# Hybrid attention block with gated output projection, residual and row normalisation

A Trainium2 kernel in Tile, and a series of changes to it. Each change is traced through the code, then its result is given.

The kernel projects the input with split-precision matmuls, runs two kinds of attention over grid and band windows, and multiplies the gated result by an output matrix in a seven-product block scheme. In `final`, TensorE accumulates the products in PSUM banks taken from the tags `"pj"` (2 slots), `"s"` (4) and `"t"` (2), and VectorE's `add` folds each bank into the residual rows `xrs[t]`. Calls with `whole=True` also run `bn_stats` into `stats[t]`; `begin` and `finish` then aggregate and normalise a row tile, while tile 3 is closed by `norm_last`. Tile supplies the semaphores and gives each bank a slot at its first write, and `tc.manual_schedule()` is entered so that the work follows the order of the code.

## The inputs

The reference program's inputs, by name, type and shape:

~~~text
x: float32 [1, 1024, 1024]
w_in: float32 [1, 1024, 3328]
rel_pos_bias: float32 [1, 8, 15, 31]
sink_logits: float32 [1, 8]
w_out: float32 [1, 1024, 1024]
ln_gain: float32 [1, 1024]
ln_bias: float32 [1, 1024]
~~~

## The kernel

This version passes the check below. Parts that the changes do not touch are left out, as marked.

~~~python
from contextlib import ExitStack
import concourse.bass as bass
import concourse.tile as tile
from concourse import mybir
from concourse.masks import make_identity
F32 = mybir.dt.float32
F32R = mybir.dt.float32r
F16 = mybir.dt.float16
I32 = mybir.dt.int32
BF16 = mybir.dt.bfloat16
AF = mybir.ActivationFunctionType
ALU = mybir.AluOpType
S = 1024
D = 1024
HD = 64
GW = 64
ROWS = 16
KT = D // 128
ALPHA = 2.0 ** 0.25
EPS = 1e-5
NEG = -1e30
PSCALE = 2.0 ** 14
MSCALE = 2.0 ** -46
QSCALE = 2.0 ** -15
LTT, LPP, BH, ND, NA, NX, F1 = 1, 6, 9, 1, 1, 8, 0.2
NSPLIT, NP = 6, 2
ORDER = ["zb0", "z0", "kb", "zb1", "qb0", "z1", "qb1", "zb2", "qb2", "k0", "qb3", "zb3", "q0", "k1", "q1",
         "k2", "q2", "k3", "q3", "z2", "z3"]
NPRO = 6
NS = 21 - NPRO
NR = 5
FILL = ORDER[NPRO:]
FILL_AT = [0, 8, 17, 25, 33, 41, 49, 57, 66, 74, 82, 90, 98, 106, 113, 121, 123, 125, 126.5, 128, 130, 133, 136]
HEAD_N = [9, 9, 6, 9, 9, 12, 12]
ZTAG = {"z3": "zv", "zb3": "zc", "z2": "zs", "zb1": "zd", "zb2": "ze"}
KO = (2, 3, 4, 5, 6, 7, 0, 1)
X1_AT = ((0,), (1,), (2,), (3, 4), (5,), (6, 7), (), ())
VA_AT = 50
VA_STEP = (0, 1, 1)
ZP = ((4, 5), (6, 7), (0, 1), (2, 3))
NSCAN, SCAN_LD = 4, (2, 3, 5, 7, 9, 11, 13, 16, 19, 22, 25, 28)
SCAN = (2, 3, 1, 0)
M_AT = [45, 50, 56, 87, 95, 104]
M_KEYS = (("A11", 0), ("A12", 0)), (("A22", 0), ("S3", 0)), (("S1", 0), ("S2", 0), ("S4", 0)), \
    (("A11", 1), ("A12", 1)), (("A22", 1), ("S3", 1)), (("S1", 1), ("S2", 1), ("S4", 1))
B_KEYS = [("B22", 2), ("B11", 0), ("B21", 0), ("B11", 1), ("B21", 1), ("B22", 0), ("B22", 1),
          ("B11", 2), ("B21", 2), ("B22", 3), ("B11", 3), ("B21", 3)]
B_LD = [60, 70, 72, 76, 78, 80, 88, 90, 92, 94, 98, 103]
B_AT = [68, 76, 78, 80, 82, 84, 90, 111, 112, 113, 118, 119]
T_KEYS = [("T1", 2), ("T1", 3), ("T2", 2), ("T2", 3), ("T3", 2), ("T3", 3), ("T4", 2), ("T4", 3)]
T_SUM = ((0, 1, 0), (1, 3, 1), (3, 3, 0), (2, 2, 3))
T_SLOT = {"T1": 0, "T3": 1, "T4": 2, "T2": 3}
T_AT, LAST = 122, range(129, 145)
T_GO = 24
POOL_Q, DVE_ADD, DVE_OWN = 2, range(112, 124), 1.1
M2_AT, M3_AT = 113, 122
LATE = 4 * 24 + LPP + 7
WORK = {"act": 0.55, "dve": 0.63, "pool": 1.2}
STEP = (1.88, 1.5, 1.2)
ROOM = {"act": 0.35, "dve": 0.5, "pool": 0.0}
WP = 256
BWIN = (0, 256, 624, 880)
VE = HD + 1
ROPE_PERM = list(range(0, 16)) + list(range(32, 48)) + list(range(16, 32)) + list(range(48, 64))
SWAP = list(range(16, 32)) + list(range(0, 16))
def hybrid_block(ctx, tc, xT, x, wt, wv, wo, bias, sink, gain, lbias, cos, sin, bmask, out):
    nc = tc.nc
    PS = bass.MemoryType.PSUM
    const = ctx.enter_context(tc.tile_pool(name="const", bufs=1))
    big = ctx.enter_context(tc.tile_pool(name="big", bufs=8))
    wp = ctx.enter_context(tc.tile_pool(name="wp", bufs=3))
    zp = ctx.enter_context(tc.tile_pool(name="zp", bufs=1))
    dram = ctx.enter_context(tc.tile_pool(name="dram", bufs=1, space=bass.MemoryType.DRAM))
    ps2 = ctx.enter_context(tc.tile_pool(name="ps2", bufs=2, space=PS))
    ps1 = ctx.enter_context(tc.tile_pool(name="ps1", bufs=1, space=PS))
    def bank(tag):
        bufs = {"pj": 2, "s": 4, "t": 2}[tag]
        return (ps1 if bufs == 1 else ps2).tile([128, 512], F32, tag=tag, name=f"ps_{tag}", bufs=bufs)
    vd = dram.tile([4, GW, ROWS, 4 * VE], F16, name="vd")
    td = dram.tile([2, 128, 4, 1024], F16, name="td")
    tf = dram.tile([2, 128, 4, 512], F32, name="tf")
    taken = [0]
    def big_tile(name, shape=(128, 2, 512), dt=F32R):
        n = taken[0]
        taken[0] += 1
        tag = "big" if n < 8 or 16 <= n < 24 or n >= 32 + NS else "big2"
        return big.tile(list(shape), dt, tag=tag, name=name)
# ... lines 88 to 93 left out
    def zslot(name, tag="z"):
        return zp.tile([128, S], F32, tag=tag, name=name, bufs=3 if tag == "z" else 1)
    identf = const.tile([128, 128], F32, name="identf")
    make_identity(nc, identf)
    vb = zp.tile([128, 8, 2, 2, HD], F16, tag="zv", name="vb", bufs=1)
    vsc = const.tile([128, 1], F32, name="vsc")
    vrs = const.tile([128, 1], F32, name="vrs")
    zc = const.tile([128, 3], F32, name="zc")
    zi = const.tile([128, 2], F32, name="zi")
    mc = const.tile([128, 1], F32, name="mc")
    wom = const.tile([128, 16], F32, name="wom")
    wog = const.tile([128, 1], F32, name="wog")
    wos = const.tile([128, 1], F32, name="wos")
    wsn = const.tile([128, 1], F32, name="wsn")
    yc = const.tile([128, 1], F32, name="yc")
    invt = const.tile([128, 2], F32, name="invt")
    NT = len(ORDER)
    unit = const.tile([128, 2], F32, name="unit")
    runit = const.tile([128, 2], F32, name="runit")
    xrs, xsc, wvs = unit[:, 0:1], runit[:, 0:1], runit[:, 1:2]
    vdq = const.tile([128, 1], F32, name="vdq")
    NW = NPRO + 1
    wm = const.tile([128, 2 * NPRO + NS], F32, name="wm")
    wg = const.tile([128, NW], F32, name="wg")
    wsc = const.tile([128, NW], F32, name="wsc")
    inv = const.tile([128, NW], F32, name="inv")
    sg = const.tile([128, 3], F32, name="sg")
    rsg = const.tile([128, 1], F32, name="rsg")
    junk = zp.tile([128, 2048], BF16, tag="ze", name="junk", bufs=1)
    warm = const.tile([128, 128], F16, name="warm")
    nc.vector.memset(warm, 0.0)
    ones = const.tile([128, 128], BF16, name="ones")
    nc.vector.memset(ones, 2.0 ** -13)
    bm = const.tile([128, 320], F32, name="bm")
    sk = const.tile([128, 4], F32, name="sk")
    nsk = const.tile([128, 4], F32, name="nsk")
    raws, parts, tiles = {}, {}, {}
    def q_tile(name):
        return tiles["kq"].tile([128, 2 * S], F16, tag="qs", name=name, bufs=2)
    def stk():
        return tiles["kq"].tile([128, S], F16, tag="ks", name="ks", bufs=8)
    ENG = ("act", "dve", "pool", "sp", "any")
    queues = {e: [] for e in ENG}
    clock = {"step": None}
    class Op:
        def __init__(self, eng, fn, deps, prio, cost=None):
            self.eng, self.fn, self.deps, self.step = eng, fn, [d for d in deps if d is not None], None
            self.cost = cost or WORK.get(eng, 0)
            self.prio, self.born, self.lag, self.fin = prio, clock["step"], 2 if eng == "sp" else 0, 0.0
            self.wait = 0
        def emit(self, eng=None):
            if self.eng == "any":
                self.eng = eng or min(self.cost, key=lambda e: due[e] + self.cost[e])
                self.cost = self.cost[self.eng]
                self.fn(self.eng)
# ... lines 149 to 164 left out
    def at_step(i):
        return STEP[0] * i - (STEP[0] - STEP[1]) * max(0, i - 121) - (STEP[1] - STEP[2]) * max(0, i - 128)
    def book(eng, work):
        if clock["step"] is not None:
            due[eng] = max(due[eng], at_step(clock["step"]))
        due[eng] += work
    def free_at(eng, room):
        return due[eng] < at_step(clock["step"] + 1) - room
    def pop(eng, n, top=1, same=False):
        q = queues[eng]
        ready = [op for op in q if op.prio <= top and all(
            d.step is not None and d.step + d.lag < clock["step"] + (same and op.prio == 0 and d.eng == "act")
            and (eng != "sp" or d.fin + 1.0 < at_step(clock["step"]))
            and (eng != "act" or d.eng != "pool" or d.fin < at_step(clock["step"])) for d in op.deps)]
        for op in sorted(ready, key=lambda op: op.prio)[:n]:
            q.remove(op)
            op.emit()
    def fill_in(eng):
        now = at_step(clock["step"])
        if eng == "pool" and sum(op.prio <= 1 for op in queues["pool"]) > POOL_Q:
            return
        ready = [op for e in (eng, "any") for op in queues[e] if op.prio > 1 and (e == eng or eng in op.cost)
                 and (eng != "dve" or clock["step"] in DVE_ADD or clock["step"] in LAST or op.cost["pool" if "pool" in op.cost else "act"] != SUM["pool"]) and all(
            d.step is not None and d.step + max(d.lag, op.wait) < clock["step"] + (d.eng == eng) and (d.eng == eng or d.fin < now)
            for d in op.deps)]
        if ready:
# ... lines 191 to 193 left out
    def need(*ops):
        for op in ops:
            if op.step is None:
                need(*op.deps)
                [q for q in queues.values() if op in q][0].remove(op)
                op.emit()
    NH = 2 * len(ORDER)
    NL = NH - 2 * NR
    def w_load(m):
        if m < NL:
            raw = wp.tile([128, 4, 128], F32, tag="wr", name=f"wr{m}", bufs=5)
            nc.sync.dma_start(raw, wt[m // 2, m % 2])
            raws[m] = raw
    def w_split(m):
        if m >= NH:
            return
        def hi():
            h = wp.tile([128, 4, 128], F16, tag="wh", name=f"wh{m}", bufs=4)
            l = wp.tile([128, 4, 128], F16, tag="wl", name=f"wl{m}", bufs=4)
            parts[m] = (h, l)
            nc.scalar.activation(h, raws[m], AF.Copy, scale=scale)
        def lo():
            h, l = parts[m]
            raw = raws.pop(m)
            nc.gpsimd.tensor_scalar(raw, raw, scale, 1.0, op0=ALU.mult, op1=ALU.mult)
            nc.gpsimd.tensor_sub(l, raw, h)
# ... lines 220 to 227 left out
    def w_scan(m):
        nc.scalar.activation(junk[:, :512], raws[m].rearrange("p k c -> p (k c)"), AF.Abs, accum_out=wm[:, m:m + 1])
    def w_scale(n):
        g, v = wg[:, n:n + 1], inv[:, n:n + 1]
        c, m = (2 * n, 2) if n < NPRO else (2 * NPRO, NS)
        ps = bank("t")
        nc.tensor.matmul(ps[:, :m], ones, wm.bitcast(BF16)[:, 2 * c + 1:2 * (c + m):2], start=True, stop=True)
        nc.vector.tensor_reduce(g, ps[:, :m], axis=mybir.AxisListType.X, op=ALU.add if n < NPRO else ALU.max)
# ... lines 236 to 264 left out
    def split_hl(h, l, src, scaled, eng):
        def hi():
            if scaled:
                nc.scalar.activation(h(), src, AF.Copy, scale=QSCALE)
            else:
                nc.scalar.copy(h(), src)
        def lo():
            if scaled:
                nc.vector.scalar_tensor_tensor(l(), src, QSCALE, h(), op0=ALU.mult, op1=ALU.subtract)
            else:
                (nc.gpsimd if eng == "pool" else nc.vector).tensor_sub(l(), src, h())
        return hi, lo
    def place(t, a, half, by_col):
        if not by_col:
            return t[a, 512 * half:512 * half + 512]
        return t[a].rearrange("p (c r) -> p c r", r=ROWS)[:, :, 8 * half:8 * half + 8]
    def taken_from(src, a, by_col):
        return src[a].rearrange("p (r c) -> p c r", c=GW) if by_col else src[a]
    def split_q(p, half, src, dep=None):
        col = dep is None
        def at_q(j, a):
            t = own("q", p, j)
            if col:
                return place(t, a, half, True)
            return t[a].rearrange("p (b h c) -> p b h c", h=2, c=64)[:, 8 * half:8 * half + 8, j, :]
# ... lines 290 to 292 left out
        for j in range(2):
            a, o = slice(64 * j, 64 * j + 64), slice(64 - 64 * j, 128 - 64 * j)
            hi, lo = split_hl(lambda j=j, a=a: at_q(j, a), lambda j=j, o=o: at_q(j, o),
                              taken_from(src, a, True) if col else src[a].rearrange("p (b c) -> p b c", c=64),
# ... lines 297 to 302 left out
    def split_k(p, half, src, dep=None):
# ... lines 304 to 307 left out
        for j in range(2):
            a, o = slice(64 * j, 64 * j + 64), slice(64 - 64 * j, 128 - 64 * j)
            hi, lo = split_hl(lambda j=j, a=a: place(own("kh", p, j), a, half, col),
                              lambda j=j, a=a: place(own("kl", p, j), a, half, col),
                              taken_from(src, a, col), dep is None, eng)
            def dup_(w, j=j, a=a, o=o):
                t = own(w, p, j)
                nc.gpsimd.tensor_copy(place(t, o, half, col), place(t, a, half, col))
# ... lines 316 to 323 left out
    def rope(ps, half):
        live = clock["step"] is not None
        sl = slice(512 * half, 512 * half + 512)
        eng, mul = ("pool", nc.gpsimd) if live else ("dve", nc.vector)
        raw = tiles["kq"].tile([128, 1024], F32, tag="va", name="rp_raw", bufs=6)[:, :512]
        sw = tiles["kq"].tile([128, 1024], F32, tag="va", name="rp_sw", bufs=6)[:, :512]
# ... lines 330 to 335 left out
    def evac(name, half, ps):
        sl = slice(512 * half, 512 * half + 512)
        kind = name.rstrip("0123")
        p = int(name[-1]) if name[-1].isdigit() else 0
# ... lines 340 to 363 left out
    def z_col(e):
        i = 0 if e in (4, 0, 5) else 1 if e == 1 else 2
        return zc[:, i:i + 1]
    groups = []
    def new_group():
        if len(groups) >= 2:
            need(*groups[-2])
        return bank("pj")
    def project(name):
        n = ORDER.index(name)
        w_split(2 * n + 2)
        for half in range(2):
            ps = new_group()
            for k in range(KT):
# ... lines 378 to 388 left out
                for i, (a, b) in enumerate(((h, x16h), (h, x16l), (l, x16h))):
                    mv = b[half, k]
                    nc.tensor.matmul(ps, a[:, k % 4, :], mv,
                                     start=(k == 0 and i == 0), stop=(k == KT - 1 and i == 2))
                    if not (k == KT - 1 and i == 2):
# ... lines 394 to 397 left out
    def run_to(c):
        while ran[0] < c:
            pump(1)
            ran[0] += 1
            for fn in events.pop(ran[0], ()):
                fn()
    def pump(n):
        while n > 0 and fill:
            try:
                next(fill[0])
                n -= 1
            except StopIteration:
                fill.pop(0)
    ordered = ExitStack()
    with ExitStack() as vctx:
        vp = vctx.enter_context(tc.tile_pool(name="vp", bufs=2))
        vw = vctx.enter_context(tc.tile_pool(name="vw", bufs=1))
        wvh, wvl = [], []
        wvm = vw.tile([128, KT], F32, name="wvm")
        ps = bank("t")
        for _ in range(26):
            nc.tensor.matmul(ps[:, :128], warm, warm, start=True, stop=True)
        wraw, xraw, nst = {}, {}, [0]
        def wv_stage(k):
            nst[0] += 1
            return vp.tile([128, 640], F32, tag=("wvr", "vt")[(nst[0] - 1) // 3 % 2], name="wvraw", bufs=3)
        def load_x(half, k, cuts=(0, 512)):
            raw = xraw[k] = vp.tile([128, 512], F32, tag="xr", name="xraw", bufs=4)
# ... lines 426 to 428 left out
            for a, b in zip(cuts, cuts[1:]):
                (nc.scalar.copy if len(cuts) == 2 else nc.vector.tensor_copy)(xh[half, k][:, a:b], raw[:, a:b])
                yield
            for a, b in zip(cuts, cuts[1:]):
                nc.vector.tensor_sub(xl[half, k][:, a:b], raw[:, a:b], xh[half, k][:, a:b].bitcast(F32))
                yield
        def load_wv(k, cuts=(0, 640)):
# ... lines 436 to 439 left out
            h = vw.tile([128, 640], F32R, tag=f"wvh{k}", name=f"wvh{k}")
            l = vw.tile([128, 640], F32R, tag=f"wvl{k}", name=f"wvl{k}")
            wvh.append(h)
            wvl.append(l)
            for a, b in zip(cuts, cuts[1:]):
                nc.scalar.copy(h[:, a:b], raw[:, a:b])
                yield
            for a, b in zip(cuts, cuts[1:]):
                (nc.gpsimd if k >= 6 else nc.vector).tensor_sub(l[:, a:b], raw[:, a:b], h[:, a:b].bitcast(F32))
                yield
        def first_tiles():
            xr = vp.tile([128, 512], F32, tag="xr", name="xraw", bufs=4)
            wr = wv_stage(0)
            h = vw.tile([128, 640], F32R, tag="wvh0", name="wvh0")
            l = vw.tile([128, 640], F32R, tag="wvl0", name="wvl0")
# ... lines 455 to 462 left out
            for a in range(2):
                xs, ws = slice(256 * a, 256 * a + 256), slice(320 * a, 320 * a + 320)
                nc.scalar.copy(h[:, ws], wr[:, ws])
                nc.vector.tensor_copy(xa[:, xs], xr[:, xs])
                nc.vector.tensor_sub(xb[:, xs], xr[:, xs], xa[:, xs].bitcast(F32))
                nc.vector.tensor_sub(l[:, ws], wr[:, ws], h[:, ws].bitcast(F32))
        def wv_sum(k):
            nc.scalar.activation(junk[:, :640], wvh[k].bitcast(F32), AF.Abs, accum_out=wvm[:, k:k + 1])
        def interleave(*gens):
            gens = list(gens)
            while gens:
                gens = [g for g in gens if next(g, g) is not g]
        def v_mms(ps, t, a, k, passes=(0, 1, 2)):
            ts = slice(128 * (t % 4), 128 * (t % 4) + 128)
            cs = slice(320 * a, 320 * a + 320)
            for i in passes:
                if t < 4:
# ... lines 480 to 486 left out
        AXX = mybir.AxisListType.X
        xm = const.tile([128, 16], F32, name="xm")
        def x_max(half, k):
            i = 8 * half + k
            nc.vector.tensor_reduce(xm[:, i:i + 1], xh[half, k] if half else xh[half, k].bitcast(F32), axis=AXX, op=ALU.max,
                                    apply_absolute_value=True)
        def x1_load(k):
            nc.sync.dma_start(xh[1, k], xT[1, k])
        least = vw.tile([32, 2], F32, name="least")
        nc.gpsimd.memset(least[:, 0:1], 2.0 ** -16)
        nc.gpsimd.memset(least[:, 1:2], 2.0 ** -30)
        def scales():
            g2 = vw.tile([128, 2], F32, name="g2")
            ta, tb = (vw.tile([128, 2, 32], F32, name=f"t{n}") for n in "ab")
            m4 = vw.tile([32, 2, 4], F32, name="m4")
# ... lines 502 to 516 left out
        def wv_again(k):
            wraw[k] = wv_stage(k)
            nc.sync.dma_start(wraw[k], wv[k])
        def wv_hi(k):
            nc.scalar.activation(wv16[k][0], wraw[k], AF.Copy, scale=wvs)
        def wv_lo(k):
            h, l = wv16[k]
            nc.vector.scalar_tensor_tensor(l, wraw.pop(k), wvs, h, op0=ALU.mult, op1=ALU.subtract)
            if k in (2, 3):
                wv_again(k - 2)
        def x0_again(k):
            xraw[k] = vp.tile([128, 512], F32, tag="xr", name="xraw2", bufs=4)
            nc.sync.dma_start(xraw[k], xT[0, k])
# ... lines 530 to 542 left out
        def t_load():
            for n in range(4):
                t = vw.tile([128, 640], F32, tag=f"wv{'hl'[n % 2]}{n // 2}", name="wot")
                wot[n] = t[:, :512]
                nc.sync.dma_start(wot[n], wo[3, :, n])
        def t_add(o, a, b):
            nc.gpsimd.tensor_sub(wot[o], wot[a], wot[b])
        def t_store():
            for n in range(4):
                nc.sync.dma_start(tf[1, :, n], wot[n])
        v32 = [vw.tile([128, 640], F32, name=f"v32_{t}") for t in range(8)]
        vm = vw.tile([128, 8], F32, name="vm")
        def v_out(ps, t, a, eng="act"):
            cs = slice(320 * a, 320 * a + 320)
            if t >= 4:
                nc.scalar.activation(v32[t][:, cs], ps[:, :320], AF.Copy, scale=vdq)
            else:
                (nc.scalar.copy if eng == "act" else nc.vector.tensor_copy)(v32[t][:, cs], ps[:, :320])
        def v_max(t):
            nc.vector.tensor_reduce(vm[:, t:t + 1], v32[t], axis=AXX, op=ALU.max, apply_absolute_value=True)
        tags = ("pj", "pj", "s", "s", "t", "t", "s", "s")
        banks = [bank(t) for t in tags]
        ordered.enter_context(tc.manual_schedule())
        first_tiles()
        interleave(load_x(0, 1), load_wv(1))
        for k in range(KT):
# ... lines 569 to 578 left out
            for j in X1_AT[k - 1] if 0 < k < 6 else ():
                x_max(1, j)
            if k < 5 or k == 6:
                interleave(*gens)
            for a in range(2):
# ... lines 584 to 596 left out
        def ahead(i):
            if i < KT:
                k = KO[i]
                wv_hi(k)
                x16_part(1, k)
                wv_lo(k)
# ... lines 603 to 611 left out
        nc.vector.tensor_mul(vdq, unit[:, 0:1], unit[:, 1:2])
        part = {i: bank(tags[i]) for i in (0, 1, 2, 3, 6, 7)}
        for i, k in enumerate(KO):
            ahead(i + 3)
# ... lines 616 to 628 left out
        def sum_load(i):
            if i < NS:
                sums[i] = big_tile(f"ws{i}", (128, 2, 4, 128), F32)
                nc.sync.dma_start(sums[i], wt[NPRO + i].rearrange("h p k c -> p h k c"))
# ... lines 633 to 638 left out
        for a in range(2):
            ps = bank(tags[4 + a])
            for k in KO:
                v_mms(ps, 6, a, k)
# ... lines 643 to 654 left out
        def table_load(nm, src, tag):
            tiles[nm] = zslot(nm, tag)
            nc.sync.dma_start(tiles[nm], src)
        vg = vw.tile([128, 1], F32, name="vg")
        def v_scale():
            nc.vector.tensor_reduce(vg, vm, axis=AXX, op=ALU.max)
            ps = bank("s")
            nc.tensor.transpose(ps[:, :128], vg.to_broadcast([128, 128]), identf)
            nc.vector.tensor_reduce(vg, ps[:, :128], axis=AXX, op=ALU.max)
# ... lines 664 to 669 left out
        def v_part(t):
# ... lines 671 to 678 left out
            if t < 8:
                vt = vp.tile([128, 10, 2, VE], F16, tag=("vt", "wvr")[t % 2], name=f"vt{t}", bufs=3)
# ... lines 681 to 694 left out
        def at(c, fn, *a):
            events.setdefault(c, []).append(lambda: fn(*a))
# ... lines 697 to 709 left out
    rawp = ctx.enter_context(tc.tile_pool(name="rawp", bufs=1, reuse_waits="tile"))
    actx = ExitStack()
    tiles["kq"] = ctx.enter_context(tc.tile_pool(name="kq", bufs=4, reuse_waits="tile"))
    ap = actx.enter_context(tc.tile_pool(name="ap", bufs=3, reuse_waits="tile"))
    tiles["ap"] = ap
    def wo_scale():
        ps = bank("t")
        nc.tensor.matmul(ps[:, :16], ones, wom.bitcast(BF16)[:, 1::2], start=True, stop=True)
        nc.vector.tensor_reduce(wog, ps[:, :16], axis=mybir.AxisListType.X, op=ALU.max)
# ... lines 719 to 725 left out
    def big_ap(shape, dt, name):
        return tiles["kq"].tile(shape, dt, tag="va", name=name, bufs=6)
    def gather_v(p):
        t = va[p] = big_ap([128, 8, 4 * VE], F16, f"va{p}")
        bulk["last"] = bulk["step"]
        nc.sync.dma_start(t, vd[p].rearrange("(k c) r e -> (c r) k e", k=8))
# ... lines 732 to 740 left out
    split = [ap.tile([128, 768], F16, name=f"split{i}", bufs=1) for i in range(NSPLIT)]
    sns = [ap.tile([128, 388], F32, name=f"sn{i}", bufs=1) for i in range(2)]
    for t in split:
        nc.gpsimd.memset(t, 0.0)
    LD = 7
# ... lines 746 to 748 left out
    def b_span(u):
        b = 8 * u[2] + u[3]
        edge = b < 2 or b > 13
        return b, 64 * max(b - 2, 0), edge
    def used(u):
        if u[0] == "b":
            b, lo, edge = b_span(u)
            if not edge:
                return lo % 128, lo % 128 + 320
        return 0, geom(u)[0] if u[0] == "a" else 128 * geom(u)[1]
# ... lines 759 to 776 left out
    def stage_qk(u):
        g, p, j, t = u
        n, _m = geom(u)
        ps = bank("s")
        lo = max(t - 1, 0) * 128
        if g == "a":
# ... lines 783 to 810 left out
        nm = ap.tile([128, 1], F32, tag="nm", name="nm", bufs=6)
# ... lines 812 to 817 left out
    def stage_exp(u):
        c = used(u)
        c = slice(c[0], c[1] + (u[0] == "b"))
        book("act", 0.2 + 0.0008 * (c.stop - c.start) + (0.2 if u[0] == "b" else 0))
        sn, nm = st.pop((u, "sn")), st.pop((u, "nm"))
        pt = st.pop((u, "ps"))
        k = units.index(u) % 4
        if k == 0 and u[0] == "b":
            st[units.index(u) // 4, "sm"] = ap.tile([128, 4], F32, tag="sm", name="sm", bufs=4)
# ... lines 827 to 829 left out
    def stage_tr(u):
        n, m = geom(u)
        pt = st.pop((u, "p"))
        hl = split[units.index(u) % NSPLIT]
        c = slice(*used(u))
        book("act", 0.06 + 0.00086 * (c.stop - c.start))
        book("dve", 0.07 + 0.00108 * (c.stop - c.start))
# ... lines 837 to 846 left out
        tr = ap.tile([128, 6, 128], F16, tag="tr", name="tr", bufs=BH)
        nc.sync.dma_start(tr[:, :2 * m, :], hl[:, s:s + 256 * m], transpose=True)
        st[u, "tr"] = tr
    def quad(q):
        g, p, j, t = units[4 * q]
        return g, p, j, t // 4
    def stage_pv(q):
        ps = st[q, "o"] = bank("t")
        for m in range(4):
            u = units[4 * q + m]
# ... lines 857 to 861 left out
            for i in range(c):
                k = (max(t - 1, 0) if g == "a" else b_span(u)[1] // 128) + i
                d = slice(0, min(128, n - 128 * i)) if g == "a" else slice(0, 128)
                if g == "a":
                    v = [va[p][d, k, VE * (2 * j + e):VE * (2 * j + e) + (VE, HD)[e]] for e in range(2)]
# ... lines 867 to 872 left out
    def stage_on(q):
        g, p, j, h = quad(q)
        ps = st.pop((q, "o"))
        ri = ap.tile([128, 4], F32, tag="ri", name="ri", bufs=4)
# ... lines 877 to 882 left out
        if j == 0:
            on[g, p, h] = ap.tile([128, 8, HD], F32, tag="on", name="on", bufs=2)
# ... lines 885 to 887 left out
    def stage_z(n):
        for _ in range(n if st.get("z") else 0):
            ps, k, h, e, m = st["z"].pop(0)
            o = ps.rearrange("p (b h c) -> p b h c", h=2, c=64)
            r = slice(64 * e, 64 * e + 64)
            z = zt[k][r, 512 * h:512 * h + 512].rearrange("p (b m c) -> p b m c", m=2, c=64)[:, :, m]
            book("dve", 0.42)
            nc.vector.scalar_tensor_tensor(z, o[64 * m:64 * m + 64, :, e], z_col(k)[r], z, op0=ALU.mult, op1=ALU.mult)
    def stage_ot(q):
# ... lines 897 to 901 left out
        need(*stk_ops.get(f"zb{p}" if g == "b" else f"z{p}", ()))
        ps = bank("t")
        book("dve", 0.67 if g == "a" else 0)
        o = on.pop((g, p, h))
# ... lines 906 to 914 left out
    junk2 = rawp.tile([128, 2, 512], F16, tag="hl", name="junk2", bufs=2)[:, 0].bitcast(BF16)
    wor = rawp.tile([128, 4, 512], F32, tag="raw", name="wor")
    scans = []
    def wo_load(i, b, *deps):
        load_ops["wor", i, b] = enq("sp", lambda: nc.sync.dma_start(wor[:, b], wo[i, :, b]), *deps)
    def wo_scan(i, b):
        def scan(eng):
            m = wom[:, 4 * i + b:4 * i + b + 1]
            if eng == "act":
                nc.scalar.activation(junk2, wor[:, b], AF.Abs, accum_out=m)
            else:
                nc.vector.tensor_reduce(m, wor[:, b], axis=mybir.AxisListType.X, op=ALU.add, apply_absolute_value=True)
        scans.append(enq("any", scan, load_ops["wor", i, b], prio=1.9,
                         cost={"act": 0.85, "dve": 0.68} if (clock["step"] or 0) > 4 else {"act": 0.85}))
    for n in range(NSCAN):
        at(190 + 6 * n, wo_load, SCAN[n // 4], n % 4)
        at(222 + 8 * n, wo_scan, SCAN[n // 4], n % 4)
    def wo_add(o, a, b):
        nc.gpsimd.tensor_sub(wor[:, o], wor[:, a], wor[:, b])
# ... lines 934 to 939 left out
    FILL_N = [48] * len(FILL) + HEAD_N
# ... lines 941 to 949 left out
    ZL, ZH = slice(0, 512), slice(512, S)
    on_eng = {"dve": nc.vector, "pool": nc.gpsimd}
    SUM, LOW = {"dve": 1.0, "pool": 1.2}, {"dve": 1.0, "pool": 1.85}
    def pair_of(t, *keys):
        for n, key in enumerate(keys):
            part[key] = t[:, n, 0, :], t[:, n, 1, :]
    def in_place(z, sl, key):
        t = z[:, sl].bitcast(F16)
        part[key] = t[:, :512], t[:, 512:]
    def lo_of(l, raw, c, h, eng):
        if eng == "dve":
            nc.vector.scalar_tensor_tensor(l, raw, c, h, op0=ALU.mult, op1=ALU.subtract)
        else:
            nc.gpsimd.tensor_scalar(raw, raw, c, 1.0, op0=ALU.mult, op1=ALU.mult)
            nc.gpsimd.tensor_sub(l, raw, h)
    def t_prep(i):
        hl = {}
        def combine(o, a, b):
            return enq("any", lambda eng: on_eng[eng].tensor_sub(wor[:, o], wor[:, a], wor[:, b]),
                       *(t_sums[-1:] or [load_ops["wor", i, b] for b in range(4)]), prio=2, cost=SUM)
        def hi(n):
            hl[n] = rawp.tile([128, 2, 512], F16, tag="hl", name=f"wohl{i}{n}", bufs=2)
            nc.scalar.activation(hl[n][:, 0], wor[:, n], AF.Copy, scale=wsn)
        def store(n):
            nc.sync.dma_start(td[i, :, n], hl[n].rearrange("p h c -> p (h c)"))
# ... lines 975 to 983 left out
    def t_soon(n):
        def load():
            t = big_tile(f"T{n}", (128, 2, 2, 512), F16)
            nc.sync.dma_start(t.rearrange("p i h c -> p i (h c)"), td[:2, :, n].rearrange("i p c -> p i c"))
            pair_of(t, *[(("T1", "T3", "T4", "T2")[n], i) for i in range(2)])
        load_ops["T", n] = enq("sp", load, *t_ops)
    t_raw, t_tile, t_fin = {}, {}, {}
    def t_late_load(n, *deps):
        key, i = T_KEYS[n]
        def load():
            t_raw[n] = wp.tile([128, 512], F32, tag="wr", name=f"tl{n}", bufs=5)
            nc.sync.dma_start(t_raw[n], tf[i - 2, :, T_SLOT[key]])
        load_ops["tl", n] = enq("sp", load, *deps)
    def t_late(n, low=LOW):
        key = T_KEYS[n]
        def hi():
            if key not in part:
                pair_of(big_ap([128, 2, 2, 512], F16, f"tp{n}"), *T_KEYS[n:n + 2])
            nc.scalar.activation(part[key][0], t_raw[n], AF.Copy, scale=wsn)
# ... lines 1003 to 1006 left out
    def x_soon(t):
        def load():
            xr_[t] = big_tile(f"xr{t}", (128, D), F32)
            nc.sync.dma_start(xr_[t], x[t])
        enq("sp", load)
    def b_load(n, *deps):
        key, i = B_KEYS[n]
        b = ("B11", "B12", "B21", "B22").index(key)
        def load():
            b_raw[n] = wp.tile([128, 512], F32, tag="wr", name=f"wob{n}", bufs=5)
            nc.sync.dma_start(b_raw[n], wo[i, :, b])
# ... lines 1018 to 1020 left out
        def hi():
            b_home(n)
            nc.scalar.activation(part[key][0], b_raw[n], AF.Copy, scale=wsn)
# ... lines 1024 to 1040 left out
    def b_home(n):
# ... lines 1042 to 1044 left out
        if key in (("B11", 0), ("B21", 0), ("B11", 1), ("B21", 1)):
            pair_of(rawp.tile([128, 4, 2, 512], F16, tag="raw", name="wo0"), *B_KEYS[n:n + 4])
        elif key in (("B11", 2), ("B11", 3)):
            pair_of(b_tile[n], *B_KEYS[n:n + 2])
        elif key in (("B22", 0), ("B22", 1)):
            pair_of(rawp.tile([128, 1, 2, 512], F16, tag="hl", name=f"wo{n}", bufs=2), key)
# ... lines 1051 to 1054 left out
    def m_split(key, src, *deps, prio=2, home=None, low=SUM):
        def hi():
            if home:
                home()
            nc.scalar.copy(part[key][0], src)
        o = enq("act", hi, *deps, prio=prio, cost=0.65)
        done[key] = [enq("any", lambda eng: on_eng[eng].tensor_sub(part[key][1], src, part[key][0]), o, prio=prio, cost=low)]
        return o, done[key][0]
    m_done = {}
    def m_queue(r):
        t = big_tile(f"m{r}", (128, 2, 2, 512), F16)
        pair_of(t, *M_KEYS[r][:2])
        m_sums(M_KEYS[r])
# ... lines 1068 to 1089 left out
    def m_home(key, i):
# ... lines 1091 to 1095 left out
        else:
            t = tiles["kq"].tile([128, 2, 512], F16, tag="ks", name=f"{key}_{i}", bufs=8)
        part[key, i] = t[:, 0], t[:, 1]
    def s_pair():
        if ("S1", 2) not in part:
            pair_of(zslot("s12").bitcast(F16).rearrange("p (i h c) -> p i h c", i=2, h=2), ("S1", 2), ("S2", 2))
# ... lines 1102 to 1106 left out
            def home(key=key):
                m_home(key, i)
            m_split((key, i), z, prio=1.7, home=home)
    LT, LP = LTT, LPP
    LO = LP + 4
    Q30 = LP + 3 + 4 * (len(units) // 4 - 2)
    NU = len(units)
    TERMS = {name: [(a, b, n) for n in range(4)] for name, a, b in (
        ("q1", "A11", "B11"), ("q2", "A12", "B21"), ("q3", "S4", "B22"), ("p4", "A22", "T4"), ("q5", "S1", "T1"),
        ("q6", "S2", "T2"), ("q7", "S3", "T3"))}
    def prod(name, t, ps, es=None, c=(0, 512)):
        o, w = c
        cs = slice(o, o + w)
        terms = TERMS[name]
        fresh = name in ("q1", "q2", "q5") or c != (0, 512)
        for e in range(len(terms)) if es is None else es:
            a, b, i = terms[e]
# ... lines 1124 to 1130 left out
    def out_head(ts, es, tag, name="q1"):
        for t in ts:
            if tag == "pj":
                obank[name, t] = new_group()
                groups.append([])
            elif tag is not None:
                obank[name, t] = bank(tag)
        for e in es:
            for t in ts:
                yield from prod(name, t, obank[name, t], [e])
    def final():
        actx.close()
        fp = ctx.enter_context(tc.tile_pool(name="fp", bufs=2, reuse_waits="tile"))
        eps = fp.tile([128, 1], F32, name="eps", bufs=1)
        nc.vector.memset(eps, EPS)
        nident = fp.tile([128, 128], F32, name="nident", bufs=1)
        nc.vector.tensor_scalar_mul(nident, identf, -1.0)
        xrs, stats = xr_, {}
        def x_load(t):
            xrs[t] = fp.tile([128, D], F32, tag="xr", name="xr", bufs=5)
            nc.sync.dma_start(xrs[t], x[t])
        def x_scale(t):
            nc.scalar.activation(xrs[t], xrs[t], AF.Copy, scale=ALPHA)
        def add(t, a, ps, c=(0, 512), whole=False):
            o, w = c
            xv = xrs[t][:, 512 * a + o:512 * a + o + w]
            nc.vector.scalar_tensor_tensor(xv, ps[:, o:o + w], yc, xv, op0=ALU.mult, op1=ALU.add)
            finish()
            if whole:
                bn(t, a, c)
        def bn(t, a, c):
            o, w = c
            if t not in stats:
                stats[t] = fp.tile([128, 8, 6], F32, name=f"stats{t}", bufs=1)
            b = 128 if t == 3 else 512
            for i in range(w // b):
                n = (512 * a + o) // b + i
                nc.vector.bn_stats(stats[t][:, n, :], xrs[t][:, b * n:b * n + b])
        def row_stats(t):
            mv = fp.tile([128, 2], F32, tag="mv", name="mv")
            nc.vector.bn_aggr(mv, stats[t][:, :8 if t == 3 else 2, :])
            sd = fp.tile([128, 1], F32, tag="sd", name="sd")
            nc.scalar.activation(sd, mv[:, 1:2], AF.Sqrt, bias=eps)
            return mv, sd
        def row_scale(mv, sd):
            rstd = fp.tile([128, 1], F32, tag="rstd", name="rstd")
            nc.vector.reciprocal(rstd, sd)
            nmr = fp.tile([128, 1], F32, tag="nmr", name="nmr")
            nc.vector.tensor_scalar(nmr, mv[:, 0:1], rstd, -1.0, op0=ALU.mult, op1=ALU.mult)
            return rstd, nmr
        HP, HQ, H1 = slice(0, 384), slice(384, 512), slice(512, 1024)
        def norm_ahead(t):
            nc.gpsimd.tensor_mul(xrs[t][:, HP], xrs[t][:, HP], gb[:, HP])
        def norm_last(t):
            ts = slice(128 * t, 128 * t + 128)
            xr, pn = xrs[t], bank("t")
            for _ in range(40):
                nc.tensor.matmul(gq[:, :128], warm, warm, start=True, stop=True)
            nc.tensor.matmul(pn[:, HP], identf, xr[:, HP], start=True, stop=False)
            dm, ds = (fp.tile([128, 128], F32, name=n, bufs=1) for n in ("dm", "ds"))
            mv = fp.tile([128, 2], F32, tag="mv", name="mv")
            nc.vector.bn_aggr(mv, stats[t])
            sd = fp.tile([128, 1], F32, tag="sd", name="sd")
            nc.scalar.activation(dm, nident, AF.Copy, scale=mv[:, 0:1])
            nc.scalar.activation(sd, mv[:, 1:2], AF.Sqrt, bias=eps)
            nc.scalar.activation(ds, identf, AF.Copy, scale=sd)
            rstd = fp.tile([128, 1], F32, tag="rstd", name="rstd")
            nc.tensor.matmul(pn[:, HP], dm, gb[:, HP], start=False, stop=False)
            nc.tensor.matmul(pn[:, HP], ds, bb[:, HP], start=False, stop=True)
            halves = (H1, gp, bp), (HQ, gq[:, 128:256], gq[:, 256:384])
            for h, g, _ in halves:
                nc.vector.scalar_tensor_tensor(xr[:, h], xr[:, h], mv[:, 0:1], g, op0=ALU.subtract, op1=ALU.mult)
                if h is H1:
                    nc.vector.reciprocal(rstd, sd)
            for h, _, o in halves:
                nc.vector.scalar_tensor_tensor(xr[:, h], xr[:, h], rstd, o, op0=ALU.mult, op1=ALU.add)
                if h is H1:
                    nc.sync.dma_start(out[ts, h], xr[:, h])
            nc.scalar.activation(xr[:, HP], pn[:, HP], AF.Copy, scale=rstd)
            nc.sync.dma_start(out[ts, HQ], xr[:, HQ])
            nc.scalar.dma_start(out[ts, HP], xr[:, HP])
        begun = []
        def begin(t):
            begun.append((t, *row_stats(t)))
        def finish():
            while begun:
                norm(*begun.pop())
        def norm(t, *st_):
            ts = slice(128 * t, 128 * t + 128)
            xr, ha, hb = xrs[t], slice(512, 1024), slice(0, 512)
            mv, sd = st_ or row_stats(t)
            rstd, nmr = row_scale(mv, sd)
            both = t in (0, 4, 7)
            h = slice(0, 1024) if both else hb
            nc.scalar.activation(xr[:, h], xr[:, h], AF.Identity, bias=nmr, scale=rstd)
            if not both:
                nc.vector.scalar_tensor_tensor(xr[:, ha], xr[:, ha], mv[:, 0:1], gp, op0=ALU.subtract, op1=ALU.mult)
                nc.vector.scalar_tensor_tensor(xr[:, ha], xr[:, ha], rstd, bp, op0=ALU.mult, op1=ALU.add)
                nc.sync.dma_start(out[ts, ha], xr[:, ha])
            for h in (ha, hb) if both else (hb,):
                norm_half(t, h)
        def norm_half(t, h):
            xr = xrs[t]
            nc.gpsimd.tensor_mul(xr[:, h], xr[:, h], gb[:, h])
            nc.gpsimd.tensor_add(xr[:, h], xr[:, h], bb[:, h])
            nc.sync.dma_start(out[128 * t:128 * t + 128, h], xr[:, h])
        x_load(5)
        x_load(2)
        x_scale(0)
        a, b = ([obank.get((name, t)) for t in range(4)] for name in ("q2", "q1"))
        m_last(lambda: add(0, 0, b[0]))
        x_load(6)
        gb, bb = big_tile("gb", (128, D), F32), zslot("bb")
        nc.sync.dma_start(gb, gain.partition_broadcast(128))
        nc.sync.dma_start(bb, lbias.partition_broadcast(128))
        for t in (3, 7):
            x_load(t)
# ... lines 1248 to 1252 left out
        def run(name, t, ps, *args):
            list(prod(name, t, ps, *args))
            return ps
        def q5(t):
            cb.append(run("q5", t, bank("t")))
            add(4 + t, 1, cb[t])
        def q6(t):
            run("q6", t, b[t])
            add(t, 1, b[t])
        def q7(t):
            run("q7", t, b[t])
            add(4 + t, 1, b[t], whole=True)
        def q3(t):
            run("q3", t, cb[t])
            add(t, 1, cb[t], whole=True)
            begin(t)
            if t > 1:
                finish()
        def p4(t):
            run("p4", t, b[t])
            add(4 + t, 0, b[t], whole=True)
            begin(4 + t)
            if t > 1:
                finish()
        def q2(t, *es):
            a[t] = a[t] or bank("pj" if t == 3 else "s")
            run("q2", t, a[t], *es)
        def c11(t):
            add(t, 0, a[t], whole=True)
        cb = [run("q5", t, bank("t"), range(3)) for t in range(2)]
        q2(0, (3,))
        q2(1, (3,))
        q6(0)
        for t in range(2):
            run("q5", t, cb[t], (3,))
            add(4 + t, 1, cb[t])
        add(1, 0, b[1])
        c11(0)
        q7(0)
        c11(1)
        x_scale(2)
        q3(0)
        x_scale(6)
        add(2, 0, b[2])
        q6(1)
        p4(0)
        gp, bp = bank("pj"), bank("s")
        nc.scalar.copy(gp, gb[:, H1])
        nc.scalar.copy(bp, bb[:, H1])
        q5(2)
        q7(1)
        x_scale(3)
        q3(1)
        add(3, 0, b[3])
        q6(2)
        p4(1)
        x_scale(7)
        q2(2)
        q7(2)
        c11(2)
        gq = bank("s")
        nc.scalar.copy(gq[:, 128:256], gb[:, HQ])
        nc.scalar.copy(gq[:, 256:384], bb[:, HQ])
        q5(3)
        add(3, 1, cb[3])
        q6(3)
        q3(2)
        q7(3)
        p4(2)
        p4(3)
        q2(3)
        c11(3)
        norm_ahead(3)
        for c, tag in ((0, 256), "t"), ((256, 128), "s"), ((384, 128), "t"):
            add(3, 1, run("q3", 3, bank(tag), None, c), c, whole=True)
        norm_last(3)
    def m_last(between):
        z, za = zt[ZP[3][1]], zt[ZP[3][0]]
        need(*done["S3", 3])
        for key in ("A12", "A22", "S1", "S2", "S4"):
            m_home(key, 3)
        def hi(key, src):
            nc.scalar.copy(part[key, 3][0], src)
        def lo(eng, key, src):
            eng.tensor_sub(part[key, 3][1], src, part[key, 3][0])
# ... lines 1338 to 1350 left out
        lo(nc.gpsimd, "S1", za[:, ZH])
    fill.extend((out_head((0,), range(3), "pj"), out_head((1,), range(3), "pj"), out_head((0, 1), (3,), None),
                 out_head((0,), range(3), "s", "q2"), out_head((1,), range(3), "s", "q2"),
                 out_head((2,), range(4), "s"), out_head((3,), range(4), "s")))
# ... lines 1355 to 1367 left out
    for i in range(-LD, NU + LO):
# ... lines 1369 to 1455 left out
        held = [op.prio for op in queues["act"] if op.prio <= 1]
        pop("act", NA if 0 in held or i < 105 and len(held) < 5 else 2)
        pop("pool", NP)
        for eng in ("pool", "act", "dve")[:3 if i in DVE_ADD or i in LAST or len(scans) and i <= T_GO + 8 else 2]:
            for _ in range(2):
                if free_at(eng, ROOM[eng]):
# ... lines 1462 to 1468 left out
def _host(inputs):
# ... lines 1470 to 1511 left out
    sg = np.tile(np.repeat([-1.0, 1.0], 16), 2)
    arr["cos"] = np.tile(c[f], (2, 1)).astype(np.float32)
    arr["sin"] = np.tile(s[f] * sg[:, None], (2, 1)).astype(np.float32)
# ... lines 1515 to 1517 left out
_NAMES = ["xT", "x", "wt", "wv", "wo", "bias", "sink", "gain", "lbias", "cos", "sin", "bmask"]
def kernel(**inputs):
# ... lines 1520 to 1524 left out
    for name in _NAMES:
        a = host[name]
        arrays[f"in_{name}"] = a
        args.append(nc.dram_tensor(f"in_{name}", a.shape, mybir.dt.from_np(a.dtype), kind="ExternalInput").ap())
    o = nc.dram_tensor("out_0", (1024, 1024), F32, kind="ExternalOutput").ap()
# ... lines 1530 to 1534 left out
~~~

## The check

Each version is built for the chip and then run in the instruction-level simulator with its race detector on. The run must end, and the outputs must be finite and agree with the reference within bounds. A version can fail by a data race (a PSUM bank conflict among them), a semaphore race, a deadlock, NaN or inf, wrong values, a read of memory that it has not written, or a refusal by the build. The simulator fills memory that was never written with NaN and refuses most reads of bytes that still belong to an earlier tile. Tile gives a tile its slot at its first write; tiles of one tag take their slots in the order in which the code first writes them, while other ready work may be reordered; a deadlock over slots is found when the kernel is built.

## Change 1, to the kernel above

~~~diff
--- before.py
+++ after.py
@@ -1162,7 +1162,7 @@
             o, w = c
             if t not in stats:
                 stats[t] = fp.tile([128, 8, 6], F32, name=f"stats{t}", bufs=1)
-            b = 128 if t == 3 else 512
+            b = 128 if t == 7 else 512
             for i in range(w // b):
                 n = (512 * a + o) // b + i
                 nc.vector.bn_stats(stats[t][:, n, :], xrs[t][:, b * n:b * n + b])
@@ -1228,7 +1228,8 @@
                 nc.vector.scalar_tensor_tensor(xr[:, ha], xr[:, ha], rstd, bp, op0=ALU.mult, op1=ALU.add)
                 nc.sync.dma_start(out[ts, ha], xr[:, ha])
             for h in (ha, hb) if both else (hb,):
-                norm_half(t, h)
+                if t != 7:
+                    norm_half(t, h)
         def norm_half(t, h):
             xr = xrs[t]
             nc.gpsimd.tensor_mul(xr[:, h], xr[:, h], gb[:, h])
@@ -1323,6 +1324,8 @@
         q2(3)
         c11(3)
         norm_ahead(3)
+        norm_half(7, slice(0, 512))
+        norm_half(7, slice(512, 1024))
         for c, tag in ((0, 256), "t"), ((256, 128), "s"), ((384, 128), "t"):
             add(3, 1, run("q3", 3, bank(tag), None, c), c, whole=True)
         norm_last(3)
~~~

The change gives 128-column `bn_stats` pieces to row tile 7 instead of row tile 3, and moves tile 7's two `norm_half` calls from `norm` to just after `norm_ahead(3)`. Two things are to be checked: whether `bn` writes every slot of `stats[3]` that `norm_last` aggregates, and whether the slots of `stats[7]` that `row_stats(7)` aggregates cover the whole row.

`c11(3)` calls `add(3, 0, a[3], whole=True)`, and the closing loop calls `add` for half 1 with widths 256, 128 and 128. Under `b = 128 if t == 7 else 512`, tile 3 has `b` equal to 512. `range(w // b)` is `range(1)` for the first call, which writes slot 0, and `range(0)` for the other three, which write nothing. `norm_last` runs `nc.vector.bn_aggr(mv, stats[t])` over all 8 slots, so slots 1 to 7 are read without a writer. `fp` opens after `actx.close()`, so those bytes hold the NaN fill or an earlier tile's data; the check admits neither.

For tile 7, `q7(3)` fills slots 4 to 7 and `p4(3)` slots 0 to 3. `row_stats(7)` takes `:2`, which is columns 0 to 255 of 1024. That is a second fault, and it executes earlier, but it reads written bytes and could show only in the final comparison. The moved `norm_half` calls follow `norm(7)` and touch no statistics. The run stops at the read of `stats[3]`.

Verdict: it reads memory that it has not written, or goes out of bounds.

Result: the version read memory that it had not written, or went out of bounds.

~~~text
RuntimeError: Attempt to read data for sbuf tensor stats3_6157 (id: 767) accessed memory that's potentially conflicting with
  - tr_5345 (line 847, 
~~~

## Change 2, to the kernel above

~~~diff
--- before.py
+++ after.py
@@ -1168,7 +1168,7 @@
                 nc.vector.bn_stats(stats[t][:, n, :], xrs[t][:, b * n:b * n + b])
         def row_stats(t):
             mv = fp.tile([128, 2], F32, tag="mv", name="mv")
-            nc.vector.bn_aggr(mv, stats[t][:, :8 if t == 3 else 2, :])
+            nc.vector.bn_aggr(mv, stats[t][:, :8 if t == 7 else 2, :])
             sd = fp.tile([128, 1], F32, tag="sd", name="sd")
             nc.scalar.activation(sd, mv[:, 1:2], AF.Sqrt, bias=eps)
             return mv, sd
@@ -1228,7 +1228,8 @@
                 nc.vector.scalar_tensor_tensor(xr[:, ha], xr[:, ha], rstd, bp, op0=ALU.mult, op1=ALU.add)
                 nc.sync.dma_start(out[ts, ha], xr[:, ha])
             for h in (ha, hb) if both else (hb,):
-                norm_half(t, h)
+                if t != 7:
+                    norm_half(t, h)
         def norm_half(t, h):
             xr = xrs[t]
             nc.gpsimd.tensor_mul(xr[:, h], xr[:, h], gb[:, h])
@@ -1323,6 +1324,8 @@
         q2(3)
         c11(3)
         norm_ahead(3)
+        norm_half(7, slice(0, 512))
+        norm_half(7, slice(512, 1024))
         for c, tag in ((0, 256), "t"), ((256, 128), "s"), ((384, 128), "t"):
             add(3, 1, run("q3", 3, bank(tag), None, c), c, whole=True)
         norm_last(3)
~~~

The change makes `row_stats` aggregate eight slots for row tile 7 rather than tile 3, and issues tile 7's two `norm_half` calls after `norm_ahead(3)` instead of inside `norm`. Two things are to be checked: whether `norm(7)` has scaled both halves of `xrs[7]` before the moved calls, and whether `bn` has written every slot of `stats[7]` that `bn_aggr` reads.

`p4(3)` runs `add(4 + t, 0, b[t], whole=True)`, then `begin(4 + t)`, and because 3 exceeds 1 it calls `finish()`, which runs `norm(7)`. There `both` is true, so one `AF.Identity` activation covers `slice(0, 1024)`. The moved calls stand after `p4(3)`, `q2(3)`, `c11(3)` and `norm_ahead(3)`, and Tile orders their reads of `xrs[7]` behind that activation. The move is well placed.

In `bn`, tile 7 still has `b` equal to 512. `q7(3)` passes half 1 and writes slot 512 // 512 = 1; `p4(3)` passes half 0 and writes slot 0. `stats[7]` therefore has 2 of its 8 slots written. `begin(7)` calls `row_stats(7)`, whose `:8 if t == 7 else 2` now selects all 8, so `bn_aggr` reads slots 2 to 7 without a writer. The tile comes from `fp`, opened after `actx.close()`, and nothing of this kernel's statistics lies in those bytes.

The read is refused inside `begin(7)`, before `norm(7)` and the moved calls. On a chip, stale bytes would enter the mean and variance.

Verdict: it reads memory that it has not written, or goes out of bounds.

Result: the version read memory that it had not written, or went out of bounds.

~~~text
RuntimeError: Attempt to read data for sbuf tensor stats7_6083 (id: 758) accessed memory that's potentially conflicting with
  - tr_5345 (line 847, 
~~~

## Change 3, to the kernel above

~~~diff
--- before.py
+++ after.py
@@ -1162,7 +1162,7 @@
             o, w = c
             if t not in stats:
                 stats[t] = fp.tile([128, 8, 6], F32, name=f"stats{t}", bufs=1)
-            b = 128 if t == 3 else 512
+            b = 128 if t == 7 else 512
             for i in range(w // b):
                 n = (512 * a + o) // b + i
                 nc.vector.bn_stats(stats[t][:, n, :], xrs[t][:, b * n:b * n + b])
~~~

The change makes `bn` cut row tile 7, rather than row tile 3, into 128-column pieces for `bn_stats`, and leaves the readers of `stats` as they are. Two things are to be checked: whether the slots of `stats[7]` that `row_stats(7)` reads describe the full row, and whether the `whole=True` adds of tile 3 fill every slot of `stats[3]` that `norm_last` reads.

Tile 7 now has `b` equal to 128. `q7(3)` passes half 1 and writes slots 4 to 7, and `p4(3)` passes half 0 and writes slots 0 to 3. `row_stats(7)` still takes `:8 if t == 3 else 2`, so it aggregates slots 0 and 1, which describe columns 0 to 255 of 1024. The statistics of tile 7 are wrong, yet every byte read there has been written, so only the final comparison could show it.

Tile 3 has `b` equal to 512. `c11(3)` adds a full half, `w // b` is 1, and slot 0 is written. The three closing pieces have widths 256, 128 and 128, so `w // b` is 0 each time and `bn_stats` is not issued. `norm_last` then runs `nc.vector.bn_aggr(mv, stats[t])` over 8 slots, of which 7 have no writer. `fp` is opened after `actx.close()`, so those slots hold fill or an earlier tile's bytes. This read is refused while the kernel runs, ahead of any comparison; a chip would aggregate stale data.

Verdict: it reads memory that it has not written, or goes out of bounds.

Result: the version read memory that it had not written, or went out of bounds.

~~~text
RuntimeError: Attempt to read data for sbuf tensor stats3_6163 (id: 767) accessed memory that's potentially conflicting with
  - tr_5345 (line 847, 
~~~

## Change 4, to the kernel above

~~~diff
--- before.py
+++ after.py
@@ -1296,9 +1296,11 @@
         add(2, 0, b[2])
         q6(1)
         p4(0)
-        gp, bp = bank("pj"), bank("s")
+        gp, bp, gq = bank("pj"), bank("s"), bank("s")
         nc.scalar.copy(gp, gb[:, H1])
         nc.scalar.copy(bp, bb[:, H1])
+        nc.scalar.copy(gq[:, 128:256], gb[:, HQ])
+        nc.scalar.copy(gq[:, 256:384], bb[:, HQ])
         q5(2)
         q7(1)
         x_scale(3)
~~~

The change takes a `gq` bank and fills it next to `gp` and `bp`, while the later `gq = bank("s")` and its two copies stay in place. Two things are to be checked: whether `q2(2)` can get an `"s"` slot for `a[2]` with the added tile in that tag, and whether `norm_last` reads a `gq` whose columns 128 to 384 hold the copied values.

`bank("s")` has 4 slots. The `out_head` calls in `fill.extend` place `a[0]`, `a[1]`, `b[2]` and `b[3]` there. `c11(0)` and `c11(1)` are the last uses of `a[0]` and `a[1]`, and both precede `gp, bp, gq = bank("pj"), bank("s"), bank("s")`. So `bp` and the added `gq` take those two slots, and all 4 are held. The added tile's only accesses are its two `nc.scalar.copy` calls, because the name is rebound before `norm_last` runs. Those copies precede `q2(2)`, so the tile is released and `a[2]` takes its slot.

`c11(2)` is the last use of `a[2]`, and the later `gq = bank("s")` follows it into that slot. Its two copies fill columns 128 to 384. In `norm_last` the forty `warm` matmuls write `gq[:, :128]` with `start=True`. The Trainium skill's page "PSUM — Partial Sum Buffer" states that such a matmul clears the bank's status bits and leaves bytes outside its output unchanged. The two `scalar_tensor_tensor` operands taken from `gq` therefore hold the gain and bias columns.

Verdict: it passes the check.

Result: the version passed the check.
